# A change to a kernel

A Trainium2 kernel in Tile. Each change is traced through the code before it is run; then its result is given, and at the end why.

## The inputs

From the reference program:

~~~python
D_MODEL = 1024
BATCH = 1
SEQ = 256
DEPTH = 1
N_MIXERS = 2
EPS = 1e-6
ATT_Q_HEADS = 16
ATT_KV_HEADS = 4
ATT_GROUP = ATT_Q_HEADS // ATT_KV_HEADS
ATT_HEAD_DIM = 64
WINDOW = 128
ATT_BLOCK = 128
REL_BUCKETS = 32
REL_MAX_DIST = 128
RET_HEADS = 4
RET_QK_DIM = D_MODEL // RET_HEADS
RET_V_DIM = 2 * RET_QK_DIM
RET_CHUNK = 128
ROPE_BASE = 10000.0
FFN_HIDDEN = -(-8 * D_MODEL // (3 * 256)) * 256
DEPTH_2 = 2
GRID_W = 64
CTX_LEN = 256
LN_EPS = 1e-5
HEAD_DIM = 64
N_HEADS_A = D_MODEL // (2 * HEAD_DIM)
V_DIM = 2 * HEAD_DIM
QK_W = N_HEADS_A * 2 * HEAD_DIM
V_W = N_HEADS_A * V_DIM
ATTN_OUT = V_W
ATTN_SCALE = HEAD_DIM ** -0.5
Q_BLOCK = 128
ROPE_AXIS_PAIRS = HEAD_DIM // 4
CHUNK = 128
SGU_GROUPS = 4
SGU_W = D_MODEL // 2
SGU_GC = SGU_W // SGU_GROUPS
AB_IN = 2 * QK_W + V_W + 2 * SGU_W
AB_OUT = ATTN_OUT + SGU_W
AB_SPLITS = [QK_W, 2 * QK_W, 2 * QK_W + V_W, 2 * QK_W + V_W + SGU_W]
POOL_WINDOWS = (2, 4, 8, 16)
N_POOL_GROUPS = len(POOL_WINDOWS)
P_HEADS = 8
def setup_inputs(seed=0):
    out = dict(first_inputs(seed))
    for name, value in second_inputs(seed + 1).items():
        if name != "x":
            out[name + "_2"] = value
    return out
def setup_inputs(seed=0):
    import zlib
    import numpy as np
    out = dict(_drawn_inputs(seed))
    spreads = {}
    factors = {'att_sink': 64.0,
     'mix_norm_pre': 3.535,
     'mix_norm_post': 2.702,
     'ffn_norm_post': 3.246,
     'ada_b_2': 2.995,
     'diff_lam_2': 5.476,
     'diff_norm_g_2': 23.652,
     'sgu_ln_g_2': 22.225,
     'sgu_ln_b_2': 45.488,
     'sgu_b_2': 7.431,
     'pool_scale_2': 4.878}
    for name, (base, spread) in spreads.items():
        noise = np.random.default_rng([zlib.crc32(name.encode()), seed]).standard_normal(out[name].shape)
        drawn = base * np.exp(spread * noise) if base else spread * noise
        out[name] = __import__('jax').numpy.asarray(drawn.astype(out[name].dtype))
    for name, factor in factors.items():
        out[name] = (out[name] * factor).astype(out[name].dtype)
    return out
~~~

## The kernel

This version passes the check below. Parts that the changes do not touch are left out, as marked.

~~~python
import math
from contextlib import ExitStack
import numpy as np
import concourse.bass as bass
import concourse.tile as tile
from concourse import mybir
from concourse._compat import with_exitstack
F32 = mybir.dt.float32
F32R = mybir.dt.float32r
F16 = mybir.dt.float16
I32 = mybir.dt.int32
U32 = mybir.dt.uint32
AF = mybir.ActivationFunctionType
OP = mybir.AluOpType
AX = mybir.AxisListType.X
P = 128
D = 1024
KD = 8
NTOK = 256
FFT = 22
EPS = 1e-6
LN_EPS = 1e-5
ALPHA = 4.0 ** 0.25
LAM_INIT = 0.8 - 0.6 * math.exp(-0.3 * 0)
NEG = -3.0e38
GSC = 16384.0
PAIRS = [(a, 16 // (a + 1)) for a in range(16)]
NCAND = sum(n for _, n in PAIRS)
C_MPRE, C_MPOST, C_FPRE, C_FPOST = 0, 8, 16, 24
C_AB1, C_AB2 = 32, 80
C_LNG, C_LNB = 176, 208
C_DNG, C_SGUB, C_PSC = 240, 241, 245
NCOLS = 253
K_ID, K_REV, K_COS, K_SIN, K_CAND = 0, 128, 256, 384, 512
NK = 512 + 64
LOOK = 2
class _Weights:
    def __init__(self, plan, load, split):
        self.plan, self.load, self.split = plan, load, split
        self.raw, self.parts = {}, {}
        self.loaded = self.done = self.used = 0
    def load_to(self, n):
        while self.loaded < min(n, len(self.plan)):
            self.raw[self.loaded] = self.load(self.plan[self.loaded][1])
            self.loaded += 1
    def split_to(self, n):
        while self.done < min(n, len(self.plan)):
            self.load_to(self.done + 1)
            r = self.raw.pop(self.done)
            self.parts[self.done] = self.split(r, self.plan[self.done][2])
            self.done += 1
            self.load_to(self.done + LOOK)
    def ahead(self, n):
        self.split_to(self.used + n)
    def use(self, key, look=LOOK):
        assert self.plan[self.used][0] == key, (self.plan[self.used][0], key)
        self.split_to(self.used + 1 + look)
        w = self.parts.pop(self.used)
        self.used += 1
        return w
def _plan(t):
    p = [(("q", j), t["att_q"][j], None) for j in range(8)]
    p += [(("o", k), t["att_o"][k], None) for k in range(8)]
    for j in range(FFT):
        p += [(("fi", j, z), t["ffn_in"][z * FFT + j], None) for z in range(2)]
    p += [(("fo", k), t["ffn_out"][k], None) for k in range(FFT)]
    for g in AB_ORDER:
        p += [(("ab", g, k), t["ab_in"][g, k], None) for k in range(4)]
    p += [(("abo", k), t["ab_out"][k], BIG[AB_OUT_ORDER.index(k) % 2] if k in AB_OUT_ORDER[-TAIL:] else None) for k in AB_OUT_ORDER]
    for li in range(2):
        if li == 1:
            p += [(("pi", k), t["pool_in"][k], "pool" if k == 0 else None) for k in range(8)]
            p += [(("pg", k), t["pool_grp"][k], "big") for k in range(2)]
            p += [(("po", k), t["pool_out"][k], BIG[k % 2] if k >= 8 - TAIL else None) for k in range(8)]
        p += [(("wq", li, g), t["wq"][li, g], "pool" if g in Q_POOL else None) for g in range(16)]
        def u(a, b):
            return [(("u", li, e), t["u"][li, e], "pool" if e in U_POOL or e in U_POOL0 else None) for e in range(a, b)]
        def v(a, b, offload=()):
            return [(("v", li, e), t["v"][li, e], "pool" if e in offload else BIG[e % 2] if e >= P - TAIL else None) for e in range(a, b)]
        p += u(0, 112) + v(0, 16) + u(112, 128) + v(16, 64, V_POOL) + v(64, 128)
    return p
TAIL = 4
NEXT = 3
BIG = ("big", "big")
AB_ORDER = (2, 0, 6, 7, 3, 4, 1, 5)
AB_OUT_ORDER = (8, 9, 10, 11, 0, 1, 2, 3, 4, 5, 6, 7)
Q_POOL = (0, 9, 12, 15)
U_POOL0 = (2, 5, 8, 11, 14)
U_POOL = tuple(range(65, 112, 6))
V_POOL = tuple(range(16, 62, 2))
@with_exitstack
def tile_two_blocks(ctx: ExitStack, tc: tile.TileContext, t: dict, taps=None):
    nc = tc.nc
    ctx.enter_context(nc.allow_non_contiguous_dma(reason="bias table and small rows"))
    taps = taps or {}
    const = ctx.enter_context(tc.tile_pool(name="const", bufs=1))
    p_t4 = ctx.enter_context(tc.tile_pool(name="t4", bufs=4))
    p_raw = ctx.enter_context(tc.tile_pool(name="raw", bufs=5))
    p_hi = ctx.enter_context(tc.tile_pool(name="hi", bufs=3))
    p_lo = ctx.enter_context(tc.tile_pool(name="lo", bufs=3))
    p_h = ctx.enter_context(tc.tile_pool(name="hT", bufs=1))
    p_big = ctx.enter_context(tc.tile_pool(name="big", bufs=7))
    p_s1 = ctx.enter_context(tc.tile_pool(name="s1", bufs=5))
    p_sm = ctx.enter_context(tc.tile_pool(name="sm", bufs=16))
    p_c8 = ctx.enter_context(tc.tile_pool(name="c8", bufs=6))
    p_pk = ctx.enter_context(tc.tile_pool(name="pk", bufs=1))
    ps_mm = ctx.enter_context(tc.tile_pool(name="mm", bufs=8, space=bass.MemoryType.PSUM))
    p_dr = ctx.enter_context(tc.tile_pool(name="dr", bufs=1, space=bass.MemoryType.DRAM))
    ctx.enter_context(tc.manual_schedule())
    adma = nc.scalar.dma_start
    vec, act, pool, pe, dma = nc.vector, nc.scalar, nc.gpsimd, nc.tensor, nc.sync.dma_start
    def tap(name, src, view=None):
        if name in taps:
            dma(out=taps[name] if view is None else view(taps[name]), in_=src)
    def tap_acc(name, acc):
        if name in taps:
            for i in range(4):
                y = s1(512)
                vec.tensor_copy(out=y, in_=acc[i])
                tap(name, y, lambda a, i=i: a[i // 2 * P:i // 2 * P + P, i % 2 * 512:i % 2 * 512 + 512])
    def mm(shape):
        n = int(np.prod(shape[1:]))
        v = ps_mm.tile([P, 512], F32, tag="mm", name="mm")[:, 0:n]
        return v.rearrange("p (a b) -> p a b", b=shape[2]) if len(shape) == 3 else v
    def t4(n=1024, dt=F32):
        b = p_t4.tile([P, 1024], F32, tag="t4", name="t4")
        return (b if dt == F32 else b.bitcast(dt))[:, 0:n]
    def s1(n=256, dt=F32):
        return p_s1.tile([P, 512], dt, tag="s1", name="s1")[:, 0:n]
    def sm(n):
        return p_sm.tile([P, 16], F32, tag="sm", name="sm")[:, 0:n]
    def c8():
        return p_c8.tile([P, 8], F32, tag="c8", name="c8")
    def big(dt=F32):
        return p_big.tile([P, 4096], dt, tag="big", name="big")
    def big_T(dt, n=16):
        b = big(dt).rearrange("p (k n) -> p k n", n=NTOK)
        return [b[:, i * n:(i + 1) * n, :] for i in range(16 // n)]
    def hT_tiles():
        return (p_h.tile([P, KD, NTOK], F32R, tag="hTh", name="hTh"),
                p_h.tile([P, KD, NTOK], F32R, tag="hTl", name="hTl"))
    def chunks_of(x):
        return [x[:, i // 2, (i % 2) * 512:(i % 2) * 512 + 512] for i in range(4)]
    def load(src):
        r = p_raw.tile([P, 1024], F32, tag="raw", name="raw")
        dma(out=r, in_=src)
        return r
    def hilo(src, hi, lo, eng=None):
        act.activation(out=hi, in_=src, func=AF.Copy)
        (eng or vec).tensor_tensor(out=lo, in0=src, in1=hi.bitcast(F32), op=OP.subtract)
    spare = []
    def split(r, eng):
        if eng and "big" in eng:
            if not spare:
                b = big(F32R).rearrange("p (z c) -> p z c", z=4)
                spare.extend([(b[:, 0], b[:, 1]), (b[:, 2], b[:, 3])])
            hi, lo = spare.pop(0)
        else:
            hi = p_hi.tile([P, 1024], F32R, tag="hi", name="hi")
            lo = p_lo.tile([P, 1024], F32R, tag="lo", name="lo")
        hilo(r, hi, lo, pool if eng and "pool" in eng else vec)
        return hi, lo
    W = _Weights(_plan(t), load, split)
    def mm3(out, parts):
        n = len(parts)
        for i, (sh, sl, mh, ml) in enumerate(parts):
            pe.matmul(out, lhsT=sh, rhs=mh, start=(i == 0), stop=False)
            pe.matmul(out, lhsT=sh, rhs=ml, start=False, stop=False)
            pe.matmul(out, lhsT=sl, rhs=mh, start=False, stop=(i == n - 1))
    def gemm_t(out, w, hT):
        wh, wl = [x.rearrange("p (k c) -> p k c", c=P) for x in w]
        mm3(out, [(wh[:, k, :], wl[:, k, :], hT[0][:, k, :], hT[1][:, k, :]) for k in range(KD)])
    def gemm_n(acc, sT, w, first, last, halves=(0, 1)):
        (sh, sl), (wh, wl) = sT, w
        cs = [slice(c * 512, c * 512 + 512) for c in range(2)]
        for hf in halves:
            o = acc[hf * 2:hf * 2 + 2]
            tk = slice(hf * P, hf * P + P)
            for c in range(2):
                pe.matmul(o[c], lhsT=sh[:, tk], rhs=wh[:, cs[c]], start=first, stop=False)
            for c in range(2):
                pe.matmul(o[c], lhsT=sh[:, tk], rhs=wl[:, cs[c]], start=False, stop=False)
            for c in range(2):
                pe.matmul(o[c], lhsT=sl[:, tk], rhs=wh[:, cs[c]], start=False, stop=last)
    def ramp(left, tail):
        if tail < TAIL:
            return LOOK if left > tail else left
        return min(left + NEXT - 1, LOOK + max(0, tail + 4 - left))
    def gemm_rows(acc, sTs, keys, first=True, pumps=0, tail=2):
        n = len(sTs)
        for k in range(n - tail):
            gemm_n(acc, sTs[k], W.use(keys[k], ramp(n - k, tail)), first and k == 0, False)
            pump(pumps)
        return [(sTs[k], W.use(keys[k], ramp(n - k, tail))) for k in range(n - tail, n)]
    def gemm_tail(acc, tail, hf):
        tk = slice(hf * P, hf * P + P)
        for c in range(2):
            cs = slice(c * 512, c * 512 + 512)
            for i, ((sh, sl), (wh, wl)) in enumerate(tail):
                o = acc[hf * 2 + c]
                pe.matmul(o, lhsT=sh[:, tk], rhs=wh[:, cs], start=False, stop=False)
                pe.matmul(o, lhsT=sh[:, tk], rhs=wl[:, cs], start=False, stop=False)
                pe.matmul(o, lhsT=sl[:, tk], rhs=wh[:, cs], start=False, stop=(i == len(tail) - 1))
    fill_q = []
    credit = [0.0]
    def fill(budget):
        credit[0] = min(credit[0] + budget, 3.0) if fill_q else 0.0
        while fill_q and credit[0] > 0:
            c, f = fill_q.pop(0)
            f()
            credit[0] -= c
    def fill_all():
        while fill_q:
            fill_q.pop(0)[1]()
    pending = []
    def pump(n):
        while n > 0 and pending:
            try:
                next(pending[0])
                n -= 1
            except StopIteration:
                pending.pop(0)
    def drain():
        pump(10 ** 6)
    mods = [const.tile([P, 48], F32, name=f"mod{i}") for i in range(4)]
# ... lines 226 to 241 left out
    def silu_row(row):
        act.activation(out=row, in_=row, func=AF.Silu)
        return row
    def row_of(col8):
        out = t4()
        for q in range(2):
            b = mm([P, 4, P])
            for i in range(4):
                pe.matmul(b[:, i, :], lhsT=col8[:, q * 4 + i:q * 4 + i + 1].to_broadcast([P, P]), rhs=ident,
                          start=True, stop=True)
            act.activation(out=out[:, q * 512:q * 512 + 512], in_=b.rearrange("p a b -> p (a b)"), func=AF.Copy)
        return out
    def row_dma(src):
        r = t4()
        dma(out=r, in_=src.partition_broadcast(P))
        return r
    def cmul(a, b):
        o = c8()
        vec.tensor_tensor(out=o, in0=a, in1=b, op=OP.mult)
        return o
    def fold(sc, sh, g=None, b=None):
        s = c8()
        if g is None:
            vec.tensor_scalar(out=s, in0=sc, scalar1=1.0, scalar2=None, op0=OP.add)
            return s, sh
        vec.scalar_tensor_tensor(out=s, in0=sc, scalar=1.0, in1=g, op0=OP.add, op1=OP.mult)
        if b is None:
            return s, sh
        o = c8()
        vec.scalar_tensor_tensor(out=o, in0=sc, scalar=1.0, in1=b, op0=OP.add, op1=OP.mult)
        vec.tensor_tensor(out=o, in0=o, in1=sh, op=OP.add)
        return s, o
    def ln_fold(li, mod):
        o = li * 16
        return fold(mod[:, 32:40], mod[:, 24:32], cols[:, C_LNG + o:C_LNG + o + 8], cols[:, C_LNB + o:C_LNB + o + 8])
    def T_banks(qs=range(4)):
        return {q: mm([P, 2, NTOK]) for q in qs}
    def T_half(bs, src, hf):
        for q, b in bs.items():
            for i in range(2):
                dc = q * 2 + i
                pe.transpose(b[:, i, hf * P:hf * P + P], src[:, hf, dc * P:dc * P + P], ident)
    def T_out(bs, sc, sh, dst, tapname=None, on_vec=(1, 3)):
        for q, b in bs.items():
            f = s1(512).rearrange("p (a b) -> p a b", b=NTOK)
            for i in range(2):
                dc = q * 2 + i
                a, o = sc[:, dc:dc + 1], sh[:, dc:dc + 1]
                if q in on_vec:
                    vec.tensor_scalar(out=f[:, i, :], in0=b[:, i, :], scalar1=a, scalar2=o, op0=OP.mult, op1=OP.add)
                else:
                    act.activation(out=f[:, i, :], in_=b[:, i, :], func=AF.Identity, scale=a, bias=o)
            if tapname:
                tap(tapname, f, lambda a, q=q: a[:, q * 2:q * 2 + 2, :])
            hilo(f, dst[0][:, q * 2:q * 2 + 2, :], dst[1][:, q * 2:q * 2 + 2, :])
    def T_part(bs, fs, q, hf, sc, sh, dst, e1, e2, e3):
        f, tk = fs[q].rearrange("p (a b) -> p a b", b=NTOK), slice(hf * P, hf * P + P)
        for i in range(2):
            a, o = sc[:, q * 2 + i:q * 2 + i + 1], sh[:, q * 2 + i:q * 2 + i + 1]
            if e1 is act:
                act.activation(out=f[:, i, tk], in_=bs[q][:, i, tk], func=AF.Identity, scale=a, bias=o)
            elif e1:
                e1.tensor_scalar(out=f[:, i, tk], in0=bs[q][:, i, tk], scalar1=a, scalar2=o, op0=OP.mult, op1=OP.add)
        hi, lo = [d[:, 2 * q:2 * q + 2, tk] for d in dst]
        if e2:
            e2.activation(out=hi, in_=f[:, :, tk], func=AF.Copy)
        if e3:
            e3.tensor_tensor(out=lo, in0=f[:, :, tk], in1=hi.bitcast(F32), op=OP.subtract)
    def rsqrt(out, var, eps, mul=1.0):
        n = out.shape[-1]
        v = sm(n)
        vec.tensor_scalar(out=v, in0=var, scalar1=mul, scalar2=eps, op0=OP.mult, op1=OP.add)
        pool.tensor_tensor(out=out, in0=v, in1=mhalf[:, 0:n], op=OP.pow)
    def rms_scale(chunks):
        ss = sm(2)
        for i in range(2):
            act.activation(out=s1(512), in_=chunks[i], func=AF.Square, scale=D ** -0.5, accum_out=ss[:, i:i + 1])
        v = sm(1)
        vec.scalar_tensor_tensor(out=v, in0=ss[:, 0:1], scalar=EPS, in1=ss[:, 1:2], op0=OP.add, op1=OP.add)
        r = sm(1)
        pool.tensor_tensor(out=r, in0=v, in1=mhalf[:, 0:1], op=OP.pow)
        return r
    def rms_mul(src, dst, hf, r):
        c, d = [chunks_of(z)[hf * 2:hf * 2 + 2] for z in (src, dst)]
        act.activation(out=d[0], in_=c[0], func=AF.Copy, scale=r)
        vec.tensor_scalar(out=d[1], in0=c[1], scalar1=r, scalar2=None, op0=OP.mult)
    def rms_half(src, dst, hf):
        rms_mul(src, dst, hf, rms_scale(chunks_of(src)[hf * 2:hf * 2 + 2]))
    def rms_rows(acc, row, hf):
        r = rms_scale(acc[hf * 2:hf * 2 + 2])
        y = [s1(512) for _ in range(2)]
        for i in range(2):
            vec.tensor_tensor(out=y[i], in0=acc[hf * 2 + i], in1=row[:, i * 512:i * 512 + 512], op=OP.mult)
        return y, r
    def rms_residual(yr, X, hf):
        y, r = yr
        for i, x in enumerate(chunks_of(X)[hf * 2:hf * 2 + 2]):
            vec.scalar_tensor_tensor(out=x, in0=y[i], scalar=r, in1=x, op0=OP.mult, op1=OP.add)
    def ln_stats(src):
        n = src.shape[-1]
        k = n // 512
        st_ = p_c8.tile([P, 2, 6], F32, tag="st", name="st")
        for i in range(k):
            vec.bn_stats(out=st_[:, i, :], in_=src[:, i * 512:i * 512 + 512])
        mv = sm(2)
        vec.bn_aggr(out=mv, in_=st_[:, 0:k, :])
        r = sm(1)
        rsqrt(r, mv[:, 1:2], LN_EPS)
        return mv[:, 0:1], r
    def ln_acc(acc, grow, X, i, stats):
        x, c = chunks_of(X)[i], i % 2
        tmp = s1(512)
        vec.tensor_tensor(out=tmp, in0=acc[i], in1=grow[:, c * 512:c * 512 + 512], op=OP.mult)
        vec.scalar_tensor_tensor(out=x, in0=x, scalar=ALPHA, in1=tmp, op0=OP.mult, op1=OP.add)
        vec.bn_stats(out=stats[:, c, :], in_=x)
    def ln_scale(stats):
        mv, r = sm(2), sm(1)
        vec.bn_aggr(out=mv, in_=stats)
        rsqrt(r, mv[:, 1:2], LN_EPS)
        return mv[:, 0:1], r
    def ln_shift(mu, r):
        nb = sm(1)
        vec.scalar_tensor_tensor(out=nb, in0=mu, scalar=-1.0, in1=r, op0=OP.mult, op1=OP.mult)
        return r, nb
    def ln_norm(X, n, i, rn, eng):
        x, o, (r, nb) = chunks_of(X)[i], chunks_of(n)[i], rn
        if eng is act:
            act.activation(out=o, in_=x, func=AF.Identity, scale=r, bias=nb)
        else:
            eng.tensor_scalar(out=o, in0=x, scalar1=r, scalar2=nb, op0=OP.mult, op1=OP.add)
    def new_stats():
        return p_c8.tile([P, 2, 6], F32, tag="st", name="st")
    def T_last(bs, fs, out):
        for q, e in ((0, (act, None, None)), (1, (vec, None, None)), (0, (None, act, vec)), (1, (None, act, None)),
                     (3, (vec, None, None)), (1, (None, None, vec)), (2, (act, act, vec)), (3, (None, act, vec))):
            T_part(bs, fs, q, 1, *out, *e)
    def T_room():
        b = big()
        return [b[:, 512 * q:512 * q + 512] for q in range(4)]
    def ln_last(acc, tail, grow, X, n, lgrow, lbrow, store):
        st_ = [new_stats() for _ in range(2)]
        xc, nn = chunks_of(X), chunks_of(n)
        def aff(i, eng, part):
            row = (lgrow, lbrow)[part][:, i % 2 * 512:i % 2 * 512 + 512]
            eng.tensor_tensor(out=xc[i], in0=(nn, xc)[part][i], in1=row, op=(OP.mult, OP.add)[part])
            if part:
                store(i, xc[i])
        gemm_tail(acc, tail, 0)
        ln_acc(acc, grow, X, 0, st_[0])
        ln_acc(acc, grow, X, 1, st_[0])
        rn = ln_shift(*ln_scale(st_[0]))
        for i in range(2):
            ln_norm(X, n, i, rn, act)
        gemm_tail(acc, tail, 1)
        ln_acc(acc, grow, X, 2, st_[1])
        aff(0, pool, 0)
        aff(0, pool, 1)
        aff(1, pool, 0)
        ln_acc(acc, grow, X, 3, st_[1])
        mu, r = ln_scale(st_[1])
        aff(1, pool, 1)
        for i in (2, 3):
            s = slice(i % 2 * 512, i % 2 * 512 + 512)
# ... lines 405 to 409 left out
    def ln_residual(acc, tail, grow, X, n, out, mid=None):
        st_ = [new_stats() for _ in range(2)]
        gemm_tail(acc, tail, 0)
        ln_acc(acc, grow, X, 0, st_[0])
        ln_acc(acc, grow, X, 1, st_[0])
# ... lines 415 to 417 left out
        ln_norm(X, n, 1, rn, act)
        bs = T_banks()
        gemm_tail(acc, tail, 1)
        T_half(bs, n, 0)
        ln_acc(acc, grow, X, 2, st_[1])
        fs = T_room()
        T_part(bs, fs, 0, 0, *out, act, act, pool)
        ln_acc(acc, grow, X, 3, st_[1])
        q1 = ln_scale(st_[1])
        T_part(bs, fs, 1, 0, *out, act, act, pool)
        T_part(bs, fs, 2, 0, *out, vec, None, None)
        rn = ln_shift(*q1)
        ln_norm(X, n, 3, rn, act)
        ln_norm(X, n, 2, rn, vec)
        T_part(bs, fs, 3, 0, *out, vec, None, None)
        T_part(bs, fs, 2, 0, *out, None, act, pool)
        T_part(bs, fs, 3, 0, *out, None, act, pool)
        if mid:
            mid(0)
        T_half(bs, n, 1)
        T_last(bs, fs, out)
        if mid:
            mid(1)
    def affine(X, n, lgrow, lbrow, engines):
        for i, (xc, nn) in enumerate(zip(chunks_of(X), chunks_of(n))):
            s = slice((i % 2) * 512, (i % 2) * 512 + 512)
            e = engines[i]
            e.tensor_tensor(out=xc, in0=nn, in1=lgrow[:, s], op=OP.mult)
            e.tensor_tensor(out=xc, in0=xc, in1=lbrow[:, s], op=OP.add)
    cols = const.tile([P, NCOLS], F32, name="cols")
    kst = const.tile([P, NK], F32, name="kst")
    xn = big().rearrange("p (z s d) -> p z s d", z=2, s=2)
    X, N = xn[:, 0], xn[:, 1]
    xspill = p_dr.tile([NTOK, D], F32, name="xspill")
    crow = t4()
    dma(out=crow, in_=t["c"].partition_broadcast(P))
    mhalf = const.tile([P, 2], F32, name="mhalf")
# ... lines 455 to 462 left out
    def kv_load(k):
        dma(out=kvw[:, k * 1024:k * 1024 + 1024], in_=t["att_kv"][k])
# ... lines 465 to 480 left out
    rb = const.tile([32, 16], F32, name="rb")
    sink = const.tile([P, 16], F32, name="sink")
    oh = t4(512)
    msk = t4(512)
    btab = p_dr.tile([16, 512], F32, name="btab")
# ... lines 486 to 491 left out
    pe.matmul(b[0:16, :], lhsT=rb, rhs=oh[0:32, :], start=True, stop=True)
    bs = T_banks()
    for hf in range(2):
        rms_half(X, N, hf)
        T_half(bs, N, hf)
        next(first)
    vec.tensor_tensor(out=msk[0:16, :], in0=b[0:16, :], in1=msk[0:16, :], op=OP.add)
    dma(out=btab, in_=msk[0:16, :])
    hT = hT_tiles()
    B2 = big()
    qT = B2[:, 0:2048].rearrange("p (j n) -> p j n", n=NTOK)
# ... lines 503 to 505 left out
    acc = [mm([P, 512]) for _ in range(2)]
    s1c = const.tile([P, 8], F32, name="s1c")
    for k2 in range(4):
# ... lines 509 to 511 left out
        vec.scalar_tensor_tensor(out=s1c[:, j:j + 2], in0=mod1[:, 8 + j:10 + j], scalar=1.0,
                                 in1=cols[:, C_MPRE + j:C_MPRE + j + 2], op0=OP.add, op1=OP.mult)
        T_out({k2: bs[k2]}, s1c, mod1[:, 0:8], hT, "h1", ())
        wh, wl = split(kvw[:, k2 * 1024:k2 * 1024 + 1024], None)
        for kk in range(2):
            k = j + kk
            w = slice(kk * 512, kk * 512 + 512)
            for hf in range(2):
                tk = slice(hf * P, hf * P + P)
                pe.matmul(acc[hf], lhsT=hT[0][:, k, tk], rhs=wh[:, w], start=(k == 0), stop=False)
                pe.matmul(acc[hf], lhsT=hT[0][:, k, tk], rhs=wl[:, w], start=False, stop=False)
                pe.matmul(acc[hf], lhsT=hT[1][:, k, tk], rhs=wh[:, w], start=False, stop=(k == 7))
    for _ in first:
        pass
# ... lines 526 to 531 left out
    def q_tile(j):
        b = mm([P, NTOK])
        gemm_t(b, W.use(("q", j), 1), hT)
        act.activation(out=qT[:, j, :], in_=b, func=AF.Copy, scale=0.125)
    for hf in range(2):
# ... lines 537 to 546 left out
    act.activation(out=vR, in_=b, func=AF.Copy)
    pending.append(ada(t["ada1"], crow, mod1, C_AB1, range(16, 40)))
    oTh, oTl = big_T(F32R, 8)
    pT_all = big()
    pT_buf = [pT_all[:, 512 * i:512 * i + 512].rearrange("p (s q) -> p s q", q=NTOK) for i in range(8)]
# ... lines 552 to 566 left out
        vec.tensor_reduce(out=m, in_=lg, axis=AX, op=OP.max)
        nm = sm(2)
        vec.tensor_scalar(out=nm, in0=m, scalar1=sk, scalar2=-1.0, op0=OP.max, op1=OP.mult)
        st["l", u] = lg, nm, sk
    def a_exp(u):
        lg, nm, sk = st.pop(("l", u))
        dn = sm(4)
        for hf in range(2):
            act.activation(out=lg[:, hf, :], in_=lg[:, hf, :], func=AF.Exp, bias=nm[:, hf:hf + 1],
                           accum_out=dn[:, hf:hf + 1])
        act.activation(out=dn[:, 2:4], in_=nm, func=AF.Exp, bias=sk)
        st["e", u] = lg, dn
    def a_norm(u):
        lg, dn = st.pop(("e", u))
        rc = sm(2)
        vec.tensor_tensor(out=rc, in0=dn[:, 0:2], in1=dn[:, 2:4], op=OP.add)
        vec.reciprocal(out=rc, in_=rc)
        vec.tensor_scalar(out=lg[:, 0, :], in0=lg[:, 0, :], scalar1=rc[:, 0:1], scalar2=None, op0=OP.mult)
        act.activation(out=lg[:, 1, :], in_=lg[:, 1, :], func=AF.Copy, scale=rc[:, 1:2])
        st["p", u] = lg
    def a_transpose(u):
        lg = st.pop(("p", u))
        b = mm([P, 2, NTOK])
        for s in range(2):
            for hf in range(2):
                pe.transpose(b[:, s, hf * P:hf * P + P], lg[:, hf, s * P:s * P + P], ident)
        pT = pT_buf[u % 8]
        act.activation(out=pT, in_=b, func=AF.Copy)
        st["t", u] = pT
    def a_values(u):
        j, par = divmod(u, 2)
        pT = st.pop(("t", u))
        if par == 0:
            st["o", j] = mm([P, NTOK])
        o = st["o", j]
        kvh = 2 * (j // 4) + par
        for s in range(2):
            pe.matmul(o[64 * par:64 * par + 64, :], lhsT=vR[:, s, kvh * 64:kvh * 64 + 64], rhs=pT[:, s, :],
                      start=(s == 0), stop=(s == 1))
    def a_out(j):
        hilo(st.pop(("o", j)), oTh[:, j, :], oTl[:, j, :])
    acc_o = []
    def o_tile(k):
        if k == 0:
            acc_o.extend(mm([P, 512]) for _ in range(4))
        gemm_n(acc_o, (oTh[:, k, :], oTl[:, k, :]), W.use(("o", k)), k == 0, False)
    for u in range(16 + 5):
        if u == 12:
            prow_c = cmul(mod1[:, 16:24], cols[:, C_MPOST:C_MPOST + 8])
        if 0 <= u - 1 < 16:
            a_norm(u - 1)
        if u < 16:
            a_scores(u)
        if u >= 5 and u % 2 == 1 and (u - 5) // 2 < 8:
            a_out((u - 5) // 2)
        if u % 2:
            W.ahead(2)
        if 0 <= u - 2 < 16:
            a_transpose(u - 2)
        if 0 <= u - 3 < 16:
            a_values(u - 3)
        if u < 16:
            a_exp(u)
        if u % 2 == 0 and u // 2 + 1 < 8:
            q_tile(u // 2 + 1)
        if u >= 16:
            o_tile(u - 16)
        pump(2 if u in (13, 17, 20) else 1)
    acc = acc_o
    prow = row_of(prow_c)
    tail = gemm_rows(acc, [(oTh[:, k, :], oTl[:, k, :]) for k in range(5, 8)], [("o", k) for k in range(5, 8)], False)
    bs = T_banks()
    gemm_tail(acc, tail, 0)
    gemm_tail(acc, tail, 1)
    yr = [rms_rows(acc, prow, 0)]
    rms_residual(yr[0], X, 0)
    drain()
    s2c, b2c = fold(mod1[:, 32:40], mod1[:, 24:32], cols[:, C_FPRE:C_FPRE + 8])
    yr.append(rms_rows(acc, prow, 1))
    r0 = rms_scale(chunks_of(X)[0:2])
    rms_residual(yr[1], X, 1)
    rms_mul(X, N, 0, r0)
    T_half(bs, N, 0)
    r1 = rms_scale(chunks_of(X)[2:4])
    W.ahead(1)
    rms_mul(X, N, 1, r1)
    T_half(bs, N, 1)
    W.ahead(2)
    tap("x1a", X, lambda a: a.rearrange("(s p) d -> p s d", p=P))
    hT = hT_tiles()
    T_out(bs, s2c, b2c, hT)
    cT = big_T(F32R, 8)
    CB = big()
    rp = [CB[:, 512 * i:512 + 512 * i] for i in range(4)]
    crow2 = CB[:, 2048:3072]
    ccrow = CB[:, 3072:4096]
    dma(out=ccrow, in_=t["c_ctx"].partition_broadcast(P))
    dma(out=crow2, in_=t["c_2"].partition_broadcast(P))
    for hf in range(2):
        dma(out=N[:, hf, :], in_=t["ctx"][hf * P:hf * P + P, :])
    mod2, mod3, modc = mods[1], mods[2], mods[3]
    pending.append(ada(t["ada2"][0], ccrow, modc, C_AB2, range(0, 16)))
    pending.append(ada(t["ada1"], crow, mod1, C_AB1, range(40, 48)))
    pending.append(ada(t["ada2"][0], crow2, mod2, C_AB2, range(0, 48)))
    uh, ul = big_T(F32R)[0], big_T(F32R)[0]
    uh2, ul2 = big_T(F32R, 8)
    uT = [(uh[:, j, :], ul[:, j, :]) if j < 16 else (uh2[:, j - 16, :], ul2[:, j - 16, :]) for j in range(FFT)]
    def ff_post(j, b):
        a = s1()
        act.activation(out=a, in_=b[:, 0, :], func=AF.Silu)
        u = s1()
        vec.tensor_tensor(out=u, in0=a, in1=b[:, 1, :], op=OP.mult)
        hilo(u, uT[j][0], uT[j][1])
    prev = None
    for j in range(FFT):
        b = mm([P, 2, NTOK])
        gemm_t(b[:, 0, :], W.use(("fi", j, 0)), hT)
        if j == 0:
            silu_row(ccrow)
            silu_row(crow2)
        if prev is not None:
            ff_post(*prev)
        pump(2 if j % 4 == 3 else 1)
        gemm_t(b[:, 1, :], W.use(("fi", j, 1)), hT)
        prev = (j, b)
        if j == 16:
            sc, sh = fold(modc[:, 8:16], modc[:, 0:8])
        if j >= 18:
            bs = T_banks([j - 18])
            for hf in range(2):
                T_half(bs, N, hf)
            T_out(bs, sc, sh, cT)
    ff_post(*prev)
    acc = [mm([P, 512]) for _ in range(4)]
    for k in range(FFT - 4):
        gemm_n(acc, uT[k], W.use(("fo", k)), k == 0, False)
        pump(1 if k % 4 else 0)
    prow = row_of(cmul(mod1[:, 40:48], cols[:, C_FPOST:C_FPOST + 8]))
    tail = gemm_rows(acc, uT[-4:], [("fo", k) for k in range(FFT - 4, FFT)], False, 1)
    sc, sh = fold(mod2[:, 8:16], mod2[:, 0:8])
    gemm_tail(acc, tail, 0)
    gemm_tail(acc, tail, 1)
    bs = T_banks()
    yr = rms_rows(acc, prow, 0)
    rms_residual(yr, X, 0)
    T_half(bs, X, 0)
    yr = rms_rows(acc, prow, 1)
    W.ahead(1)
    rms_residual(yr, X, 1)
    T_half(bs, X, 1)
    W.ahead(2)
    tap("block1", X, lambda a: a.rearrange("(s p) d -> p s d", p=P))
    hT = hT_tiles()
    T_out(bs, sc, sh, hT, "ab_hx")
    QB = big()
    qT = QB[:, 0:2048].rearrange("p (h n) -> p h n", n=NTOK)
# ... lines 723 to 726 left out
    lam = const.tile([P, 4], F32, name="lam")
    def rope(o, hf):
# ... lines 729 to 735 left out
        vec.tensor_tensor(out=tb[:, 0], in0=bb, in1=sn, op=OP.mult)
        vec.tensor_tensor(out=tb[:, 1], in0=a, in1=sn, op=OP.mult)
        vec.tensor_tensor(out=r3[:, :, 0, :], in0=a, in1=cs, op=OP.mult)
        vec.tensor_tensor(out=r3[:, :, 1, :], in0=bb, in1=cs, op=OP.mult)
        pool.tensor_tensor(out=r3[:, :, 0, :], in0=r3[:, :, 0, :], in1=tb[:, 0], op=OP.subtract)
        pool.tensor_tensor(out=r3[:, :, 1, :], in0=r3[:, :, 1, :], in1=tb[:, 1], op=OP.add)
        return r
    def nat_T(r, dst):
        b = mm([P, 4, P])
        for i in range(4):
            pe.transpose(b[:, i, :], r[:, i * P:i * P + P], ident)
        act.activation(out=dst, in_=b, func=AF.Copy)
    todo = []
    def do_next():
        if todo:
            todo.pop(0)()
    def ab_evac(gidx, o4):
        q4 = gidx % 2 * 4
        q5 = gidx % 2 * 512
        if gidx < 4:
            dst, off = (qT, 0) if gidx < 2 else (kT, 256)
            rs = {}
            def rot(hf):
                rs[hf] = rope(o4[hf], hf)
            def ctx_copy(hf):
                rs[2 + hf] = t4(512)
                act.activation(out=rs[2 + hf], in_=o4[2 + hf], func=AF.Copy)
            todo.append(lambda: rot(0))
            todo.append(lambda: rot(1))
            todo.append(lambda: nat_T(rs[0], dst[:, q4:q4 + 4, off:off + P]))
            todo.append(lambda: nat_T(rs[1], dst[:, q4:q4 + 4, off + P:off + 2 * P]))
            if gidx >= 2:
                todo.append(lambda: [ctx_copy(hf) for hf in range(2)])
                todo.append(lambda: [nat_T(rs[2 + hf], dst[:, q4:q4 + 4, hf * P:hf * P + P]) for hf in range(2)])
        elif gidx < 6:
            todo.insert(0, lambda: [act.activation(out=vA[:, (i + 2) % 4, q5:q5 + 512], in_=o4[i], func=AF.Copy)
                                 for i in range(4)])
        else:
            todo.append(lambda: [act.activation(out=(gu if gidx == 6 else gv)[:, hf, :], in_=o4[hf],
                                                func=AF.Gelu_apprx_tanh) for hf in range(2)])
    def ab_group(gidx, pumps=0):
# ... lines 777 to 779 left out
        o4 = [mm([P, 512]) for _ in range(4 if kvg else 2)]
        srcs = [(hT, 0, o4[0]), (hT, 1, o4[1])]
        if kvg:
            srcs = [(cT, 0, o4[2]), (cT, 1, o4[3])] + srcs
        def tile_mm(k2, w, srcs):
            wh, wl = w
            for (s, hf, o) in srcs:
                tk = slice(hf * P, hf * P + P)
                for kk in range(2):
                    k = k2 * 2 + kk
                    c = slice(kk * 512, kk * 512 + 512)
                    pe.matmul(o, lhsT=s[0][:, k, tk], rhs=wh[:, c], start=(k == 0), stop=False)
                    pe.matmul(o, lhsT=s[0][:, k, tk], rhs=wl[:, c], start=False, stop=False)
                    pe.matmul(o, lhsT=s[1][:, k, tk], rhs=wh[:, c], start=False, stop=(k == 7))
        for k2 in range(4):
            tile_mm(k2, W.use(("ab", gidx, k2)), srcs)
# ... lines 796 to 799 left out
    def lam_prep():
        lamv = t4(256)
        dma(out=lamv, in_=t["diff_lam"].partition_broadcast(P))
        for i in range(2):
            vec.scalar_tensor_tensor(out=s1(64), in0=lamv[:, i * 128:i * 128 + 64], scalar=1.0,
                                     in1=lamv[:, i * 128 + 64:i * 128 + 128], op0=OP.mult, op1=OP.mult,
                                     accum_out=lam[:, i:i + 1])
        act.activation(out=lam[:, 0:2], in_=lam[:, 0:2], func=AF.Exp)
        vec.tensor_tensor(out=lam[:, 2:3], in0=lam[:, 0:1], in1=lam[:, 1:2], op=OP.subtract)
        vec.tensor_scalar(out=lam[:, 3:4], in0=lam[:, 2:3], scalar1=LAM_INIT, scalar2=-1.0, op0=OP.add, op1=OP.mult)
    iota4 = const.tile([P, P, 4], F16, name="iota4")
    dng = const.tile([P, 1], F32, name="dng")
    vec.tensor_scalar(out=dng, in0=cols[:, C_DNG:C_DNG + 1], scalar1=1.0 - LAM_INIT, scalar2=None, op0=OP.mult)
# ... lines 813 to 847 left out
    while len(pending) > 1:
        pump(1)
    pending.append(ada(t["ada2"][1], crow2, mod3, C_AB2 + 48, range(0, 8)))
    for gidx, pumps in zip(AB_ORDER, (1, .5, .5, .5, 2, 2, .5, 2)):
        ab_group(gidx, pumps)
        if gidx == 7:
            gate = gate_steps()
            todo.extend([lambda: next(gate, None)] * 7)
    lam_prep()
    while todo:
        do_next()
    drain()
    def d_scores(u):
# ... lines 861 to 864 left out
        for m in range(2):
            b = mm([P, 512])
            pr = slice(64 * m, 64 * m + 64)
            pe.matmul(b, lhsT=qT[pr, h, hf * P:hf * P + P], rhs=kT[pr, h, :], start=True, stop=True)
            bk.append(b)
        mx = sm(2)
        for m in range(2):
            vec.tensor_reduce(out=mx[:, m:m + 1], in_=bk[m], axis=AX, op=OP.max)
        vec.tensor_scalar(out=mx, in0=mx, scalar1=-0.125, scalar2=None, op0=OP.mult)
        st["s", u] = e, bk, mx
    def d_exp(u):
        e, bk, mx = st.pop(("s", u))
        dn = sm(2)
        for m in range(2):
            act.activation(out=e[m], in_=bk[m], func=AF.Exp, bias=mx[:, m:m + 1], scale=0.125,
                           accum_out=dn[:, m:m + 1])
        st["e", u] = e, dn
    def d_scale(u):
        e, dn = st.pop(("e", u))
        rc = sm(2)
        vec.reciprocal(out=rc, in_=dn)
        vec.tensor_tensor(out=rc[:, 1:2], in0=rc[:, 1:2], in1=lam[:, 3:4], op=OP.mult)
        act.activation(out=e[1], in_=e[1], func=AF.Copy, scale=rc[:, 1:2])
        st["m", u] = e, rc
    def d_mix(u):
        e, rc = st.pop(("m", u))
        vec.scalar_tensor_tensor(out=e[0], in0=e[0], scalar=rc[:, 0:1], in1=e[1], op0=OP.mult, op1=OP.add)
        st["p", u] = e[0]
    def d_transpose(u):
        p = st.pop(("p", u))
        b = mm([P, 4, P])
        for s in range(4):
            pe.transpose(b[:, s, :], p[:, s * P:s * P + P], ident)
        aT = rp[u % 4].rearrange("p (s q) -> p s q", q=P)
        act.activation(out=aT, in_=b, func=AF.Copy)
        st["t", u] = aT
    def d_values(u):
        h, hf = divmod(u, 2)
        aT = st.pop(("t", u))
        if hf == 0:
            st["o", h] = mm([P, 4, P])
        ob = st["o", h]
        for s in range(4):
            pe.matmul(ob[:, hf, :], lhsT=aT[:, s, :], rhs=vA[:, s, h * P:h * P + P], start=(s == 0), stop=(s == 3))
    def d_squares(h):
        ob = st["o", h]
        ss = sm(2)
        for z in range(2):
            act.activation(out=s1(P), in_=ob[:, z, :], func=AF.Square, accum_out=ss[:, z:z + 1])
        st["q", h] = ss
    def d_rms(h):
        r = sm(2)
        rsqrt(r, st.pop(("q", h)), LN_EPS, 1.0 / P)
        st["r", h] = r
    def d_on(h):
        ob, r = st["o", h], st.pop(("r", h))
        on = s1()
        for z in range(2):
            vec.tensor_scalar(out=on[:, z * P:z * P + P], in0=ob[:, z, :], scalar1=r[:, z:z + 1], scalar2=None,
                              op0=OP.mult)
        st["n", h] = on
    def d_flip(h):
        on = st.pop(("n", h))
        b = st["o", h].rearrange("p a b -> p (a b)")[:, 256:512]
        for z in range(2):
            pe.transpose(b[:, z * P:z * P + P], on[:, z * P:z * P + P], ident)
    def d_out(h):
        b = st.pop(("o", h)).rearrange("p a b -> p (a b)")[:, 256:512]
        f = s1()
        act.activation(out=f, in_=b, func=AF.Copy, scale=dng)
        hilo(f, cat[h][0], cat[h][1])
    def at(u, first, step=2, n=8):
        h, odd = divmod(u - first, step)
        return h if not odd and 0 <= h < n else None
    iota_f = t4(512)
    dma(out=iota_f, in_=t["iota"])
    acc = None
# ... lines 942 to 945 left out
    for u in range(16 + 6):
# ... lines 947 to 968 left out
        for _ in range((2, 2, 1, 1, 1, 1)[u - 16] if u >= 16 else 0):
            if acc is None:
                acc = [mm([P, 512]) for _ in range(4)]
            k = ab_out.pop(0)
            gemm_n(acc, cat[k], W.use(("abo", k), ramp(len(ab_out) + 1, TAIL)), k == 8, False)
        if 0 <= u - 3 < 16:
            d_values(u - 3)
        if at(u, 6) is not None:
            d_flip(at(u, 6))
    scsh = ln_fold(0, mod2)
    tail = gemm_rows(acc, [cat[k] for k in ab_out], [("abo", k) for k in ab_out], False, tail=TAIL)
    def peer(li, hT, mod, before_a, ada_next, after):
        A = {}
# ... lines 982 to 985 left out
        for i in range(2):
            kt_ = t4()
            dma(out=kt_, in_=t["keys"][li][:, i * 1024:i * 1024 + 1024])
            keys.append(kt_.rearrange("p (g k) -> p g k", k=P))
        top_t = t4()
        tv = top_t[:, 0:512].rearrange("p (r k) -> p r k", k=16)
        ti = top_t[:, 512:1024].bitcast(U32).rearrange("p (r k) -> p r k", k=16)
        tops = {}
        pk16 = p_pk.tile([P, 4, NTOK], F16, tag="pk16", name="pk16")
        def grp(g):
            return A[g].rearrange("p (i n) -> p i n", n=NTOK)
        def q_group(g):
            b = mm([P, NTOK])
            gemm_t(b, W.use(("wq", li, g)), hT)
            return b
        def q_evac(g, b):
            act.activation(out=qh[:, g, :], in_=b, func=AF.Copy)
        def s_group(g):
            b = mm([P, 2, P])
            for hf in range(2):
                pe.matmul(b[:, hf, :], lhsT=qh[:, g, hf * P:hf * P + P], rhs=keys[g // 8][:, g % 8, :],
                          start=True, stop=True)
            act.activation(out=sc_[:, :, g, :], in_=b, func=AF.Copy)
            fill_q.append((2.1, lambda: top16([(sc_[:, hf, g, :], tv[:, hf * 16 + g, :], ti[:, hf * 16 + g, :])
                                               for hf in range(2)])))
        def top16(rows):
            for o in (0, 8):
                for s, v, i in rows:
                    vec.max(out=v[:, o:o + 8], in_=s)
                for s, v, i in rows:
                    vec.max_index(out=i[:, o:o + 8], in_max=v[:, o:o + 8], in_values=s)
                if o == 0:
                    for s, v, i in rows:
                        vec.match_replace(out=s, in_to_replace=v[:, 0:8], in_values=s, imm_value=NEG)
# ... lines 1020 to 1025 left out
        def cands(part):
# ... lines 1027 to 1029 left out
            if part == 0:
                tops["b"] = t4()
                vec.tensor_copy(out=tif, in_=ti.rearrange("p r k -> p (r k)"))
                vec.tensor_scalar(out=ti4[:, :, 0, :], in0=ti4[:, :, 0, :], scalar1=float(P), scalar2=None, op0=OP.mult)
            dst, src, eng = ((cs, tv4, vec), (ci, ti4, pool))[part]
            off = 0
            for a in range(9):
# ... lines 1037 to 1040 left out
        def bs_bp():
            b = tops["b"]
            return (b[:, 0:256].rearrange("p (h k) -> p h k", k=16),
                    b[:, 256:512].bitcast(U32).rearrange("p (h k) -> p h k", k=16))
        def best(h):
            bs, bp = bs_bp()
            top16([(cs[:, i, :], bs[:, i, :], bp[:, i, :]) for i in (h, h + 1)])
        def eq_of(h):
            o = (h % 4) * 800
            return scr[:, o:o + 800].rearrange("p (k c) -> p k c", c=NCAND)
        def pick_eq(h):
            bs, bp = bs_bp()
            if h == 0:
                vec.tensor_copy(out=bpf, in_=bp)
            eq = eq_of(h)
            vec.tensor_tensor(out=eq, in0=bpf[:, h, :].unsqueeze(2).to_broadcast([P, 16, NCAND]),
                              in1=cand_iota.unsqueeze(1).to_broadcast([P, 16, NCAND]), op=OP.is_equal)
            pool.tensor_tensor(out=eq, in0=eq, in1=ci[:, h, :].unsqueeze(1).to_broadcast([P, 16, NCAND]), op=OP.mult)
        def pick_sum(h):
            vec.tensor_reduce(out=idx[:, h * 16:h * 16 + 16], in_=eq_of(h), axis=AX, op=OP.add)
        def gates():
            bs, bp = bs_bp()
            vec.tensor_tensor(out=gt, in0=bs, in1=bs[:, :, 0:1].to_broadcast([P, 16, 16]), op=OP.subtract)
            act.activation(out=gt, in_=gt, func=AF.Exp)
# ... lines 1065 to 1077 left out
        def picks_T():
            for q, src in enumerate([i12[:, 0:256], i12[:, 256:512], gt.rearrange("p h k -> p (h k)")]):
                b = mm([P, NTOK])
                for hf in range(2):
                    pe.transpose(b[:, hf * P:hf * P + P], src[:, hf * P:hf * P + P], ident)
                act.activation(out=pk16[:, q, :], in_=b, func=AF.Copy)
                if q == 2:
                    vec.tensor_tensor(out=pk16[:, 3, :], in0=b, in1=pk16[:, 2, :], op=OP.subtract)
        def queue_topk():
            fill_q.append((2.0, lambda: cands(0)))
            fill_q.append((0.5, lambda: cands(1)))
            for h in range(0, 16, 2):
                fill_q.append((1.4, lambda h=h: best(h)))
            fill_q.append((0.3, gates))
            for h in range(18):
                fill_q.append((1.8, lambda h=h: [h < 16 and pick_eq(h), h >= 2 and pick_sum(h - 2)]))
            fill_q.append((2.5, decode))
            fill_q.append((0.5, picks_T))
        held = {}
        def g_hot(c, n0):
            sl = slice(n0, n0 + 8)
            def v(q):
                return pk16[:, q, sl].rearrange("p (a n) -> p a n", n=4).unsqueeze(2)
# ... lines 1101 to 1112 left out
        def g_mm(c, n0):
            o2, oh_, ol_ = held.pop(("hot", n0))
            b = mm([P, 8, 64])
            for n in range(8):
                a, m = divmod(n, 4)
                pe.matmul(b[:, n, :], lhsT=o2[:, a, :, m], rhs=oh_[:, a, :, m], start=True, stop=False)
                pe.matmul(b[:, n, :], lhsT=o2[:, a, :, m], rhs=ol_[:, a, :, m], start=False, stop=True)
            held["g", n0] = b
        def g_mult(c, n0):
            b = held.pop(("g", n0))
            for gg in range(4):
                ag = grp(c * 4 + gg)[:, :, n0:n0 + 8]
                vec.scalar_tensor_tensor(out=ag, in0=b[:, :, gg * 16:gg * 16 + 16].rearrange("p n i -> p i n"),
                                         scalar=1.0 / GSC, in1=ag, op0=OP.mult, op1=OP.mult)
        def queue_g(c):
            def step(i):
                if i >= 1 and i <= 32:
                    g_mm(c, (i - 1) * 8)
                if i < 32:
                    g_hot(c, i * 8)
                if i >= 2:
                    g_mult(c, (i - 2) * 8)
            for i in range(34):
                fill_q.append((1.9, lambda i=i: step(i)))
        a_post = []
        def a_tile(e):
            w = W.use(("u", li, e))
            if e % 2 == 0:
                held["a"] = mm([P, 2, NTOK])
            gemm_t(held["a"][:, e % 2, :], w, hT)
            while a_post:
                a_post.pop(0)()
            if e % 2 == 1:
                g, o, b = e // 16, (e % 16) - 1, held.pop("a")
                if g not in A:
                    A[g] = big()
                a_post.append(lambda: act.activation(out=grp(g)[:, o:o + 2, :], in_=b, func=AF.Gelu_apprx_tanh))
        def a_flush():
            while a_post:
                a_post.pop(0)()
        def w_pair(e2, room=None):
            w = grp(e2 // 8)[:, (e2 % 8) * 2:(e2 % 8) * 2 + 2, :]
            if room is None:
                wh, wl = [s1(512, F32R).rearrange("p (a n) -> p a n", n=NTOK) for _ in range(2)]
            else:
                wh, wl = room[:, 0], room[:, 1]
            hilo(w, wh, wl)
            held["w", e2] = wh, wl
# ... lines 1161 to 1179 left out
        held_next, tail = [], []
# ... lines 1181 to 1205 left out
        acc = [mm([P, 512]) for _ in range(4)]
# ... lines 1207 to 1232 left out
    def layer_tail(li, acc, tail, grow, scsh, mod, xn, after, ada_next=None):
        X, n = xn[:, 0], xn[:, 1]
        rows = [row_dma(t[z][2 * li:2 * li + 1, :]) for z in ("ln_g", "ln_b")]
        hT = hT_tiles()
        ln_residual(acc, tail, grow, X, n, (*scsh, hT))
        W.ahead(3)
        def before_a():
            affine(X, n, *rows, [pool] * 4)
            dma(out=xspill.rearrange("(s p) d -> p s d", p=P), in_=X)
        acc, xn, grow, tail, out = peer(li, hT, mod, before_a, ada_next, after)
        X, n = xn[:, 0], xn[:, 1]
# ... lines 1244 to 1248 left out
    def crow_next():
        row = row_dma(t["c_2"])
        silu_row(row)
        yield from ada(t["ada2"][1], row, mod3, C_AB2 + 48, range(8, 48))
    hT = {}
    zacc, held = [], []
    def pool_in(hf):
        if hf == 0:
            held.extend(W.use(("pi", k), 1 - k) for k in range(2))
            zacc.extend(mm([P, 512]) for _ in range(4))
        for k in range(2):
            gemm_n(zacc, (hT[0][:, k, :], hT[1][:, k, :]), held[k], k == 0, False, (hf,))
    def to_pool():
        o, o2 = C_LNG + 8, C_LNB + 8
        sc, sh = fold(mod3[:, 8:16], mod3[:, 0:8], cols[:, o:o + 8], cols[:, o2:o2 + 8])
        hT.update(enumerate(hT_tiles()))
        return (sc, sh, hT.values()), pool_in
    xn, rows = layer_tail(0, acc, tail, grow, scsh, mod2, xn, to_pool, crow_next)
    X, N = xn[:, 0], xn[:, 1]
    W.ahead(2)
    PB = big()
# ... lines 1270 to 1275 left out
    acc = zacc
    tail = gemm_rows(acc, [(hT[0][:, k, :], hT[1][:, k, :]) for k in range(2, 8)], [("pi", k) for k in range(2, 8)],
                     False)
# ... lines 1279 to 1282 left out
    vec.tensor_copy(out=zc[1], in_=acc[1])
    mb = [mm([P, 2, NTOK]) for _ in range(4)]
    act.activation(out=zc[2], in_=acc[2], func=AF.Copy)
    vec.tensor_copy(out=zc[3], in_=acc[3])
# ... lines 1287 to 1297 left out
    def pg_scale(g, b):
        f = s1(512).rearrange("p (a n) -> p a n", n=NTOK)
        for et in range(2):
            sc = cols[:, C_PSC + g * 2 + et:C_PSC + g * 2 + et + 1]
            if g % 2:
                vec.tensor_scalar(out=f[:, et, :], in0=b[:, et, :], scalar1=sc, scalar2=None, op0=OP.mult)
            else:
                act.activation(out=f[:, et, :], in_=b[:, et, :], func=AF.Copy, scale=sc)
        return g, f
# ... lines 1307 to 1319 left out
    acc = [mm([P, 512]) for _ in range(4)]
    tail = gemm_rows(acc, [(gTh[:, k, :], gTl[:, k, :]) for k in range(8)], [("po", k) for k in range(8)], tail=TAIL)
    def store(i, x):
        dma(out=t["out"][i // 2 * P:i // 2 * P + P, i % 2 * 512:i % 2 * 512 + 512], in_=x)
    layer_tail(1, acc, tail, grow, scsh, mod3, xn, lambda: store)
def _t5_bucket(rel):
    n = np.abs(rel)
    nf = np.maximum(n, 1).astype(np.float32)
    large = 8 + (np.log(nf / np.float32(8)) / np.float32(math.log(128 / 8)) * np.float32(8)).astype(np.int32)
    large = np.minimum(large, 15)
    return np.where(rel > 0, 16, 0) + np.where(n < 8, n, large)
def _shape_constants():
# ... lines 1332 to 1336 left out
    col = np.tile(np.arange(64, dtype=f), 4)
# ... lines 1338 to 1355 left out
    iota = np.tile(np.repeat(np.arange(P), 4).astype(f), (P, 1))
    return {"iota": iota, "kst": kst, "relhot": relhot, "band": band}
def _layout(i):
    def tT(w, n):
        return w.reshape(KD, P, n, P).transpose(2, 1, 0, 3).reshape(n, P, 1024)
    def colv(v):
        return v.reshape(-1, P).T
# ... lines 1363 to 1395 left out
def kernel(**inputs):
# ... lines 1397 to 1401 left out
    for name, a in arrays.items():
        t[name] = nc.dram_tensor(f"in_{name}_dram", a.shape, mybir.dt.from_np(a.dtype), kind="ExternalInput").ap()
    t["out"] = nc.dram_tensor("out_0_dram", (NTOK, D), F32, kind="ExternalOutput").ap()
# ... lines 1405 to 1409 left out
~~~

## The check

Each version is built for the chip and then run in the instruction-level simulator with its race detector on. The run must end, and the outputs must be finite and agree with the reference within bounds. A version can fail by a data race, a semaphore race, a deadlock, NaN or inf, wrong values, a read of memory that it has not written, or a refusal by the build. The simulator fills memory that was never written with NaN and refuses most reads of bytes that still belong to an earlier tile. Tile gives a tile its slot at its first write; tiles of one tag take their slots in the order in which the code first writes them, while other ready work may be reordered; a deadlock over slots is found when the kernel is built.

## Change 1, to the kernel above

~~~diff
--- before.py
+++ after.py
@@ -60,9 +60,9 @@
         return w
 def _plan(t):
     p = [(("q", j), t["att_q"][j], None) for j in range(8)]
-    p += [(("o", k), t["att_o"][k], None) for k in range(8)]
+    p += [(("o", k), t["att_o"][k], BIG[k % 2] if k >= 8 - O_TAIL else None) for k in range(8)]
     for j in range(FFT):
-        p += [(("fi", j, z), t["ffn_in"][z * FFT + j], None) for z in range(2)]
+        p += [(("fi", j, z), t["ffn_in"][z * FFT + j], "pool" if j + z == 0 else None) for z in range(2)]
     p += [(("fo", k), t["ffn_out"][k], None) for k in range(FFT)]
     for g in AB_ORDER:
         p += [(("ab", g, k), t["ab_in"][g, k], None) for k in range(4)]
@@ -81,6 +81,7 @@
     return p
 TAIL = 4
 NEXT = 3
+O_TAIL = 3
 BIG = ("big", "big")
 AB_ORDER = (2, 0, 6, 7, 3, 4, 1, 5)
 AB_OUT_ORDER = (8, 9, 10, 11, 0, 1, 2, 3, 4, 5, 6, 7)
@@ -634,27 +635,31 @@
         pump(2 if u in (13, 17, 20) else 1)
     acc = acc_o
     prow = row_of(prow_c)
-    tail = gemm_rows(acc, [(oTh[:, k, :], oTl[:, k, :]) for k in range(5, 8)], [("o", k) for k in range(5, 8)], False)
-    bs = T_banks()
-    gemm_tail(acc, tail, 0)
-    gemm_tail(acc, tail, 1)
-    yr = [rms_rows(acc, prow, 0)]
-    rms_residual(yr[0], X, 0)
+    tail = gemm_rows(acc, [(oTh[:, k, :], oTl[:, k, :]) for k in range(5, 8)], [("o", k) for k in range(5, 8)], False, tail=O_TAIL)
     drain()
     s2c, b2c = fold(mod1[:, 32:40], mod1[:, 24:32], cols[:, C_FPRE:C_FPRE + 8])
-    yr.append(rms_rows(acc, prow, 1))
-    r0 = rms_scale(chunks_of(X)[0:2])
-    rms_residual(yr[1], X, 1)
-    rms_mul(X, N, 0, r0)
+    gemm_tail(acc, tail, 0)
+    y0 = rms_rows(acc, prow, 0)
+    rms_residual(y0, X, 0)
+    rms_half(X, N, 0)
+    bs = T_banks()
+    gemm_tail(acc, tail, 1)
     T_half(bs, N, 0)
+    y1 = rms_rows(acc, prow, 1)
+    hT = hT_tiles()
+    out, fs = (s2c, b2c, hT), T_room()
+    T_part(bs, fs, 0, 0, *out, act, act, pool)
+    rms_residual(y1, X, 1)
+    T_part(bs, fs, 2, 0, *out, vec, None, None)
     r1 = rms_scale(chunks_of(X)[2:4])
-    W.ahead(1)
+    T_part(bs, fs, 1, 0, *out, act, act, pool)
+    T_part(bs, fs, 3, 0, *out, vec, None, None)
     rms_mul(X, N, 1, r1)
+    T_part(bs, fs, 2, 0, *out, None, act, pool)
+    T_part(bs, fs, 3, 0, *out, None, act, pool)
     T_half(bs, N, 1)
+    T_last(bs, fs, out)
     W.ahead(2)
-    tap("x1a", X, lambda a: a.rearrange("(s p) d -> p s d", p=P))
-    hT = hT_tiles()
-    T_out(bs, s2c, b2c, hT)
     cT = big_T(F32R, 8)
     CB = big()
     rp = [CB[:, 512 * i:512 + 512 * i] for i in range(4)]
~~~

### Trace

1. The diff, hunk by hunk.
 - `_plan`: the "o" rows with k = 5, 6, 7 get `BIG[...]`, which is "big". Row ("fi",0,0) gets "pool".
 - Constants: `O_TAIL = 3`.
 - Block-1 tail: `gemm_rows` gets `tail=O_TAIL`. `drain()` and `fold` move before the matmul tails, and `T_banks` moves after the first half. The norms are re-ordered, `hT_tiles` moves up, and `T_out` is replaced by `T_part`, `T_room` (one "big" tile) and `T_last`. `W.ahead(1)` and the "x1a" tap go.

2. Weight indices at the tail. Eight "q" rows come first, so ("o",5) is index 13 and ("fi",0,0) is 16. `gemm_rows` with n = 3, tail = 3 has no body trips. `ramp(3,3)`: 3 < TAIL and left > tail is false, so it returns 3. `use` then runs `split_to(13+1+3)` = 17, covering up to index 16. The next two calls use looks 2 and 1 and also give 17. The keys match the plan. The default tail was 2, and now all three tiles are held in `tail`; `gemm_tail` starts with `start=False` on banks that `o_tile(0)` opened with `first=True`. Accumulation is intact.

3. Do the hi/lo slots suffice? The three "o" tiles now leave the 3-slot pools, so index 16 takes an ordinary pair. The final `W.ahead(2)` reaches indices 16 and 17. Two pairs fit in three slots. The pool-engine subtract for index 16 has SBUF operands only, which GpSimd may access.

4. PSUM. `acc_o` holds 4 banks. `row_of` takes banks before `bs` is written. `T_banks` then needs 4, totalling 8. Would `row_of` find its banks? Yes: four slots remain outside `acc`, and `bs` is first written only by `T_half(bs, N, 0)`. This closes.

5. The norm order. `rms_rows(acc, prow, 0)` needs `acc[0:2]` complete, and `gemm_tail(acc, tail, 0)` stops those banks. `rms_residual(y0, X, 0)` precedes `rms_half(X, N, 0)`, which precedes `T_half(bs, N, 0)`. For half 1: `rms_rows`, `rms_residual(y1, X, 1)`, `rms_scale(chunks_of(X)[2:4])`, `rms_mul`, `T_half(bs, N, 1)`. Each reader follows its writer. At most two y tiles plus rotating square scratch sit in the five s1 slots.

6. T_part coverage. Half 0: q0 and q1 take all three steps. q2 and q3 take their f step on vec, then hi on act and lo on pool. Half 1 in `T_last`: q0 has f(act), hi/lo; q1 f(vec), hi, lo; q3 f(vec), then hi/lo; q2 all. All of hT's 8 chunks × 2 halves are written. The pool step reads `f` and `hi` in SBUF, never PSUM. `s2c, b2c` are formed after `drain()` finished ada columns up to 40. Values look right.

7. The spare list. `split` with "big" takes a tile holding two pairs: `spare.extend([(b[:, 0], b[:, 1]), (b[:, 2], b[:, 3])])`. By hand:
 - ("o",5): new tile S1, pair 0.
 - ("o",6): S1, pair 1; spare is empty.
 - ("o",7): new tile S2, pair 0; S2 pair 1 stays in `spare`.
 Before the change every user was even: abo 4, v of layer 0 4, pg 2, po 4, v of layer 1 4. Three new users make the parity odd.

8. Who next uses S2's second pair? The first of the abo tail rows, AB_OUT_ORDER[-4:] = 4, 5, 6, 7. So S2 has accessors from attention to the abo tail, and its slot is not released between. In the FFN the live "big" tiles are xn, cT, CB, uh, ul, the uh2/ul2 tile and S2: 7 of `bufs=7`. That just fits. In the ab phase, allocations are partly left out (lines 723 to 726, 813 to 847), so no count is made there.

9. Continue the list. abo row 4 takes S2 pair 1; row 5 S3 pair 0; row 6 S3 pair 1; row 7 S4 pair 0. S4 pair 1 stays in `spare`. The next "big" user is ("v",0,124), since `e >= P - TAIL`. S4 was written for abo row 7 and will be accessed again only at v 124, so it occupies a slot through most of `peer(0, ...)`.

10. What does peer need of "big"? The order is `u(0, 112) + v(0, 16) + u(112, 128) + ...`. `a_tile` takes `A[g] = big()` per g = e // 16 when not already set. First trip e = 1: g = 0. Middle e = 49: g = 3. Last before any v: e = 111, g = 6. Each group is 16 × 256 = 4096 fp32, a full tile. Groups 0 to 6 must all exist before v 0..15 consume group 0 through `w_pair`'s `grp(0)`. That is 7 tiles, with a pool of 7.

11. Could part of A live elsewhere? Lines 982 to 985 and some before u are left out, so A might be seeded there with aliases. The printed pools give little room: t4 has 4 × 4 KiB and holds keys and tops, and hT (16 KiB, one buffer) is read by `gemm_t` for every u. No other printed pool has 16 KiB tiles. `xspill` empties xn out to DRAM during this stretch, consistent with every big slot being needed by A.

12. Consequence. With S4 live, only 6 slots can serve 7 groups. The first write of the seventh group waits for S4's release. That release needs v 124's split and matmuls, which follow v 0..123, which need the groups' values, the seventh included. The seventh waits on S4 and S4 on the seventh. The schedule is manual, so nothing moves v 124's split earlier, and its look-ahead is only a few entries. The cycle has no exit.

13. Weighing. Arithmetic, PSUM and engine operands of the new tail close. The riskiest effect is the odd count of "big" splits, leaving half a tile pinned across peer, or possibly already in the unseen ab phase. Either way the first failure would be a slot cycle found at the build, before any values exist. The forecast is a deadlock; the doubt lies in the left-out lines of peer and of how big tiles are seeded.

Verdict before the run: it deadlocks (chance of passing: 10 in 100).

### Result

The version deadlocked.

~~~text
DeadlockException: Deadlock detected!
Tile big_3542 (needed by I-4400, InstActivation from kernel.py::776) is waiting for a slot of tag 'big' (without tag= or offset=, a tile's tag is its name) of pool 'big' (bufs=7); all of that tag's slots are held by big_101, big_1229, big_1391, big_1392, big_3540, big_3541, big_3547.
Tile raw_4442 (needed by I-4443, InstDMACopy from kernel.py::147) is waiting for a slot of tag 'raw' (without tag= or offset=, a tile's tag is its name) of pool 'raw' (bufs=5); all of that tag's slots are held by raw_4316, raw_4368, raw_4397, raw_4410, raw_4428.
If the tiles on a line above must be live at the same time, raise bufs= for their tag or give some of them another tag.
  line 1410, in kernel: with tile.TileContext(nc) as tc:
~~~

## Trying a fix

Step 7 found the odd count. Its pinned half most likely is `big_1229`, held into the ab phase, so `big_3542` for the Gelu at I-4400 finds all 7 slots taken. The first refusal comes before step 12's place in `peer`. An even number of "o" splits is needed.

~~~diff
--- before.py
+++ after.py
@@ -61,5 +61,5 @@
 def _plan(t):
     p = [(("q", j), t["att_q"][j], None) for j in range(8)]
-    p += [(("o", k), t["att_o"][k], BIG[k % 2] if k >= 8 - O_TAIL else None) for k in range(8)]
+    p += [(("o", k), t["att_o"][k], BIG[k % 2] if k > 8 - O_TAIL else None) for k in range(8)]
     for j in range(FFT):
         p += [(("fi", j, z), t["ffn_in"][z * FFT + j], "pool" if j + z == 0 else None) for z in range(2)]
~~~

Rows 6 and 7 now fill one "big" tile, `spare` is empty before the FFN, and later users stay even. The new load is on the hi and lo pools: ("o",5), ("fi",0,0) and ("fi",0,1) fill exactly three slots, and the next pair waits only for `gemm_tail`, already issued. That closes. What remains is a value or race fault in the re-ordered tail that the deadlock hid. Chance of passing: 88 in 100.

The patched version passed the check.

The run confirms that an even count of "big" splits removes the cycle; it does not show which tile `big_1229` is, and the patched version was not run on a chip. The patch cures the fault and gives up only row ("o",5)'s place in a "big" tile. The try's "the Gelu at I-4400" is false: with the change's five added lines, line 776 is the `vA` copy in `ab_evac`. No other place needs mending.

## Why change 1 failed

`split` gives out a `big` tile in halves, and where a later user takes the second half, as here, the slot is free only when both halves have been used. After an odd number of users the slot stays held until a later user takes and finishes the other half, so the phases in between must fit in one slot fewer. The rule comes from `spare` and from the slots that the message lists; the `big` tiles of the ab phase are allocated partly in left-out lines, so not all of the seven holders can be named from the print. Before the change every user took 4 or 2 pairs, so no half was left over. The waiting tile is that of `vA`, written before the "abo" tail that could finish the pinned one.

On a chip. The build stops while the instructions are being ordered, so no program exists and nothing reaches a chip.

The trace in hindsight. The outcome was right and its root was reached, but the place was wrong. Steps 7 and 8 decided it, and hold: the odd count leaves a half that stays held until the "abo" tail.

Step 12 is false on where the cycle closes: "The seventh waits on S4 and S4 on the seventh". The build stopped earlier, in the ab phase, on `vA`. Steps 9 to 12 describe a point never reached.

Step 8 made no count for the ab phase because lines are left out, and step 13 kept that phase only as a possibility. The patched version, which only moves row ("o",5) out of the `big` tiles and so makes the count even, passed and so bears out step 7. Step 11 also rested on left-out lines.

To carry over. When a change sends more tiles through a helper that hands out halves of a shared tile, count the users between phases: where a later user takes the other half, an odd count pins a slot until that user has finished with it, so add that slot to every phase in between.
